# A change to a kernel

A Trainium2 kernel in raw Bass. Each change is traced through the code before it is run; then its result is given, and at the end why.

## The inputs

From the reference program:

~~~python
D_MODEL = 1024
BATCH = 1
SEQ = 1024
DEPTH = 1
HEAD_DIM = 64
ATTN_HEADS_PER_GROUP = 8
DILATED_GROUPS = ((128, 1), (512, 4), (2048, 16))
N_GROUPS = 3
ATTN_WIDTH = ATTN_HEADS_PER_GROUP * HEAD_DIM
N_ATTN_HEADS = N_GROUPS * ATTN_HEADS_PER_GROUP
QBLOCK = 128
N_BUCKETS = 32
MAX_DISTANCE = 2048
RWKV_HEADS = 8
RWKV_HEAD_SIZE = 64
RWKV_WIDTH = RWKV_HEADS * RWKV_HEAD_SIZE
DECAY_LORA = 64
AAA_LORA = 64
GN_EPS = 64e-5
RMS_EPS = 1e-6
QKV_COLS = 3 * N_GROUPS * ATTN_WIDTH
OFF_ATTN_GATE = QKV_COLS
OFF_RWKV = OFF_ATTN_GATE + ATTN_WIDTH
RWKV_SHIFT_COLS = 3 * RWKV_WIDTH + DECAY_LORA + AAA_LORA
OFF_RWKV_GATE = OFF_RWKV + RWKV_SHIFT_COLS
OFF_MERGE = OFF_RWKV_GATE + RWKV_WIDTH
IN_COLS = OFF_MERGE + 2 * D_MODEL
GRID_W = 64
CTX_LEN = 256
MLA_HEADS = 8
QK_NOPE = 64
QK_ROPE = 32
QK_DIM = QK_NOPE + QK_ROPE
V_DIM = 64
Q_LORA = 384
KV_LORA = 256
ROPE_THETA = 10000.0
Q_BLOCK = 128
F_GROUPS = 4
F_GROUP_DIM = 128
D_F = F_GROUPS * F_GROUP_DIM
OFF_Q = 0
def setup_inputs(seed=0):
    out = dict(first_inputs(seed))
    for name, value in second_inputs(seed + 1).items():
        if name != "x":
            out[name + "_2"] = value
    return out
def setup_inputs(seed=0):
    import zlib
    import numpy as np
    out = dict(_drawn_inputs(seed))
    spreads = {}
    factors = {'rwkv_w_up': 3.317,
     'rwkv_ln_b': 7.772,
     'ctx_2': 8.0,
     'c_ctx_2': 8.0,
     'b_mod_2': 6.295,
     'norm1_g_2': 8.0,
     'q_a_norm_g_2': 8.0,
     'kv_a_norm_g_2': 8.0,
     'w_q_up_2': 6.768,
     'q_norm_g_2': 8.0,
     'k_norm_g_2': 8.0,
     'norm2_g_2': 8.0}
    for name, (base, spread) in spreads.items():
        noise = np.random.default_rng([zlib.crc32(name.encode()), seed]).standard_normal(out[name].shape)
        drawn = base * np.exp(spread * noise) if base else spread * noise
        out[name] = __import__('jax').numpy.asarray(drawn.astype(out[name].dtype))
    for name, factor in factors.items():
        out[name] = (out[name] * factor).astype(out[name].dtype)
    return out
~~~

## The kernel

This version passes the check below. Parts that the changes do not touch are left out, as marked.

~~~python
import math
from contextlib import ExitStack
import numpy as np
import concourse.bass as bass
from concourse import mybir
F32 = mybir.dt.float32
F32R = mybir.dt.float32r
BF16 = mybir.dt.bfloat16
U32 = mybir.dt.uint32
ALU = mybir.AluOpType
ACT = mybir.ActivationFunctionType
X = mybir.AxisListType.X
# ... lines 13 to 90 left out
def build(nc, A, out):
# ... lines 92 to 135 left out
    with ctx:
# ... lines 137 to 450 left out
        def rwkv(hp):
# ... lines 452 to 476 left out
                      + [OFF_Z + m * P for m in range(4)] + [OFF_MERGE + m * P for m in range(16)])
            PIECES = len(starts)
            FIRST = 2 * RW
            def piece_load(sp, i):
                if i >= 2:
                    sp.wait_ge(S("st_hi"), i - 1)
                    sp.wait_ge(S("st_lo"), i - 1)
                sp.dma_start(raw[:, i % 2], wcols(w_in, starts[i], starts[i] + P)).then_inc(S(f"st_raw{i % 2}"), 16)
            def piece_high(act, i):
                if i >= PIECES:
                    return
                act.wait_ge(S(f"st_raw{i % 2}"), 16 * (i // 2 + 1))
                if i >= 3:
                    act.wait_ge(S("st_mm"), 2 * (i - 3) + 2)
                high(act, whi[:, i % 3], raw[:, i % 2]).then_inc(S("st_hi"), 1)
            def piece_low(dve, i):
                if i >= PIECES:
                    return
                dve.wait_ge(S("st_hi"), i + 1)
                low(dve, wlo[:, i % 3], raw[:, i % 2], whi[:, i % 3]).then_inc(S("st_lo"), 1)
            def blocks_in(sp, c):
                sp.wait_ge(S("rw_ldump"), 64 * (c + 1))
                for half in range(2):
                    for blk in range(4):
                        o = half * 64 + blk * SUB
                        sp.dma_start(lt[half * 64 + 16 * c:half * 64 + 16 * c + 16, blk, :, :],
                                     l_d[16 * c:16 * c + 16, o:o + SUB, o:o + SUB]).then_inc(S("rw_lin"), 16)
            unit = [0]
            def piece_products(pe, count, banks):
                for _i in range(count):
                    n, k = divmod(unit[0], KD)
                    unit[0] += 1
                    i, x = divmod(n, 2)
                    if k == 0:
                        if x == 0:
                            pe.wait_ge(S("st_hi"), i + 1)
                            pe.wait_ge(S("st_lo"), i + 1)
                        if n >= len(banks):
                            pe.wait_ge(S("st_ev"), n - len(banks) + 1)
                    mm = products(pe, ps[:, banks[n % len(banks)], :], (whi[:, i % 3, k, :], wlo[:, i % 3, k, :]),
                                  tuple(h[:, k, x * 512:(x + 1) * 512] for h in hp), k == 0, k == KD - 1)
                    if k == KD - 1:
                        mm.then_inc(S("st_mm"), 1)
            def gate_store(act, n):
                act.wait_ge(S("st_ev"), n + 1)
                act.dma_start(gates_d[:, n // 2 - RW, n % 2 * 512:(n % 2 + 1) * 512], zo[:, n % 2, :]
                              ).then_inc(S(f"st_out{n % 2}"), 16)
            def gate_evac(act, n, banks, split=True):
                act.wait_ge(S("st_mm"), n + 1)
                if n >= FIRST + 2:
                    act.wait_ge(S(f"st_out{n % 2}"), 16 * ((n - FIRST) // 2))
                act.activation(zo[:, n % 2, :], ps[:, banks[n % len(banks)], :],
                               ACT.Silu if n // 2 < RW + 8 else ACT.Sigmoid).then_inc(S("st_ev"), 1)
                if n not in (FIRST, 2 * EDGE[0], 2 * EDGE[1]):
                    gate_store(act, n - 1)
                if n % 2 and split:
                    piece_high(act, n // 2 + 3)
            line_stack = ExitStack()
            tab = sb(line_stack, "rel_tab", [33, 24])
            hot = sb(line_stack, "hot", [33, 3, 384])
            line = sb(line_stack, "line", [HEADS, 3, 384])
            def constants_in(sp):
                with nc.allow_non_contiguous_dma("per-channel vectors"):
                    for dst, src in ((ident[:, :], A["c_ident"]), (tab[0:32, :], A["rel_bias"]), (hot[:, :, :], A["c_hot"]),
                                     (gains[:, 0, :], vec(A["pre_norm_gain"][0]))):
                        sp.dma_start(dst, src).then_inc(S("c_in"), 16)
            def lines_out(sp):
                sp.wait_ge(S("at_line"), 1)
                sp.dma_start(line_d.rearrange("g h y -> h g y"), line[:, :, :]).then_inc(S("at_line_out"), 16)
            def lines_on_pe(pe):
                pe.wait_ge(S("c_in"), 64)
                pe.wait_ge(S("at_tab"), 1)
                for g in range(3):
                    mm = pe.matmul(ps[0:HEADS, g, 0:384], tab[:, g * HEADS:(g + 1) * HEADS], hot[:, g, :],
                                   start=True, stop=True)
                mm.then_inc(S("at_line_mm"), 1)
                pe.wait_ge(S("at_line"), 1)
            def lines_on_dve(dve):
                dve.memset(tab[32:33, :], MASKED).then_inc(S("at_tab"), 1)
                dve.wait_ge(S("c_in"), 64)
# ... lines 557 to 573 stand in the diff
                   head={"sp": {0: constants_in, 4: lines_out}, "pe": lines_on_pe, "dve": lines_on_dve})
            line_stack.close()
            wide = ExitStack()
            kv = sb(wide, "kv", [P, 8, T + 1])
            rl = sb(wide, "rl", [P, 5, T + 1])
            def place_of(c):
                return rl[:, c, :] if c < 4 else rl[:, 4, :] if c == 12 else kv[:, c - 4, :]
            MODS = 12
            with ExitStack() as st:
                diff = wraw[:, 2, :]
                cv = sb(st, "cv", [P, KD, 2])
                cz = sb(st, "cz", [P, KD, 32])
                bm = sb(st, "bm", [P, 6, KD])
                mw = sb(st, "mod_w", [P, 2, KD, 512])
                mr = wraw[:, 3, 0:512]
                sel = sb(st, "mod_sel", [P, 2])
                banks = (0, 1, 2, 3, 4, 5)
                block = st.enter_context(nc.Block())
                @block.sync
                def _(sp):
                    with nc.allow_non_contiguous_dma("per-channel vectors"):
                        sp.dma_start(cv[:, :, 0], vec(A["c_2"][0])).then_inc(S("mod_in"), 16)
                        sp.dma_start(cv[:, :, 1], vec(A["c_ctx_2"][0])).then_inc(S("mod_in"), 16)
                        sp.dma_start(bm[:, :, :], A["b_mod_2"][0].rearrange("(s k p) -> p s k", p=P, s=6)
                                     ).then_inc(S("mod_in"), 16)
                    for i in range(3, EDGE[0] + 4):
                        piece_load(sp, i)
                @block.gpsimd
                def _(gp):
                    for s_ in range(MODS):
                        if s_ >= 2:
                            gp.wait_ge(S("mod_mm"), s_ - 1)
                        gp.dma_start(mw[:, s_ % 2], wcols(A["w_mod_2"][0], 512 * s_, 512 * s_ + 512)
                                     ).then_inc(S(f"mod_w{s_ % 2}"), 16)
                    for g in range(3):
                        gp.dma_start(lines_d[g], bass.AP(tensor=line_d.tensor, offset=g * HEADS * 384,
                                                         ap=[[384, HEADS], [0, P], [1, 384]])
                                     ).then_inc(S("at_lines"), 16)
                @block.tensor
                def _(pe):
                    def mod_rows(s_):
                        pe.wait_ge(S(f"mod_w{s_ % 2}"), 16 * (s_ // 2 + 1))
                        pe.wait_ge(S("mod_c"), 1)
                        if s_:
                            pe.wait_ge(S("mod_r"), s_)
                        for k in range(KD):
                            q = 32 * (k % 4)
                            mm = pe.matmul(ps[q:q + 32, 6, :], cz[:, k, :], mw[:, s_ % 2, k, :],
                                           start=(k < 4), stop=(k >= 4))
                        mm.then_inc(S("mod_mm"), 1)
                    def mod_columns(s_):
                        pe.wait_ge(S("mod_r"), s_ + 1)
                        if s_:
                            pe.wait_ge(S("mod_ev"), s_)
                        else:
                            pe.wait_ge(S("mod_sel"), 1)
                        for c in range(4):
                            mm = pe.matmul(ps[:, 7, 2 * c:2 * c + 2], mr[:, c * P:(c + 1) * P], sel[:, :],
                                           start=True, stop=True)
                        mm.then_inc(S("mod_col"), 1)
                    for n in range(FIRST):
                        piece_products(pe, KD, banks)
                        s_ = n // 2
                        if n % 2 and s_ < MODS:
                            mod_rows(s_)
                        if n % 2 and s_:
                            mod_columns(s_ - 1)
                    piece_products(pe, 2 * KD, banks)
                @block.scalar
                def _(act):
# ... lines 644 to 649 stand in the diff
                        high(act, place_of(order[m])[:, 1 + x * 512:513 + x * 512], ps[:, banks[n % 6], :]
                             ).then_inc(S("st_ev"), 1)
                        if x:
                            piece_high(act, m + 3)
                            if m < MODS:
                                act.wait_ge(S("mod_mm"), m + 1)
                                if m:
                                    act.wait_ge(S("mod_col"), m)
                                high(act, mr[:, :], ps[:, 6, :]).then_inc(S("mod_r"), 1)
                    gate_evac(act, FIRST, banks)
                    gate_evac(act, FIRST + 1, banks, split=False)
                    gate_store(act, FIRST + 1)
                @block.vector
                def _(dve):
                    link = Link(dve, "dve_link")
                    dve.wait_ge(S("rw_c"), 16 * len(pairs))
                    dve.memset(cz[:, :, :], 0.0).then_inc(S("mod_zero"), 1)
                    dve.tensor_reduce(sel[:, :], ident[:, :].rearrange("p (j v) -> p v j", v=32)[:, 0:2, :], X, ALU.add
                                      ).then_inc(S("mod_sel"), 1)
# ... lines 669 to 674 stand in the diff
                        dve.wait_ge(S("st_ev"), 2 * m + 2)
                        link(dve.tensor_tensor(diff[:, :], piece[:, 0:T], piece[:, 1:T + 1], ALU.subtract))
                        link(dve.scalar_tensor_tensor(piece[:, 1:T + 1], diff[:, :], mix[:, order[m]:order[m] + 1],
                                                      piece[:, 1:T + 1], ALU.mult, ALU.add))
                        if m:
                            s_ = m - 1
                            dve.wait_ge(S("mod_col"), s_ + 1)
                            part, c = s_ // 2, 4 * (s_ % 2)
                            dve.tensor_tensor(modv[:, part, c:c + 4, :], ps[:, 7, 0:8].rearrange("p (c v) -> p c v", v=2),
                                              bm[:, part, c:c + 4].unsqueeze(2).to_broadcast([P, 4, 2]), ALU.add
                                              ).then_inc(S("mod_ev"), 1)
            with ExitStack() as st:
                def t_(n):
                    return sb(st, "rw_" + n, [P, T])
                sig, a, cs, csm, pi, kk, w1, w2 = map(t_, ["sig", "a", "cs", "csm", "pi", "kk", "w1", "w2"])
                ar0, bt = wraw[:, 2, :], wraw[:, 3, :]
                nr = sb(st, "rw_nr", [P, 2 * NT])
                half_ = sb(st, "rw_half", [P, 2 * NT])
                mask = sb(st, "rw_mask", [P, P])
                pr_, pp = sig, csm
                banks = (6, 7)
                two = lambda b: ps[:, b:b + 2, :].rearrange("p a b -> p (a b)")
                to_scan = lambda c, j: scan_d[:, :, c, j, :].rearrange("n p t -> p n t")
                by_tile = lambda ap: ap.rearrange("p (n t) -> p n t", t=P)
                block = st.enter_context(nc.Block())
                @block.sync
                def _(sp):
                    def dump(c, g):
                        sp.wait_ge(S("rw_lev"), 4 * c + 2 * g + 2)
                        for par in range(2):
                            at = (2 * c + par) * NT + 4 * g
                            sp.dma_start(l_d[at:at + 4].rearrange("n s t -> s n t"), lbuf[:, par]
                                         ).then_inc(S("rw_ldump"), 16)
                    sp.dma_start(mask[:, :], A["c_mask_ar"][:, 0:P]).then_inc(S("rw_min"), 16)
                    piece_load(sp, 18)
                    piece_load(sp, 19)
                    piece_load(sp, 20)
                    dump(0, 0)
                    dump(0, 1)
                    piece_load(sp, 21)
                    blocks_in(sp, 0)
                    piece_load(sp, 22)
                    piece_load(sp, 23)
                    dump(1, 0)
                    dump(1, 1)
                    piece_load(sp, 24)
                    blocks_in(sp, 1)
                    piece_load(sp, 25)
                    dump(2, 0)
                    dump(2, 1)
                    piece_load(sp, 26)
                    blocks_in(sp, 2)
                    piece_load(sp, 27)
                    dump(3, 0)
                    dump(3, 1)
                @block.tensor
                def _(pe):
                    def lower(c, g):
                        pe.wait_ge(S("rw_pool"), c + 1)
                        pe.wait_ge(S("rw_ar0"), c + 1)
                        if 2 * c + g:
                            pe.wait_ge(S("rw_lev"), 2 * (2 * c + g))
                        for j in range(4):
                            cut = slice((4 * g + j) * P, (4 * g + j + 1) * P)
                            for par in range(2):
                                rows = slice(64 * par, 64 * par + 64)
                                mm = pe.matmul(ps[:, 4 + par, j * P:(j + 1) * P], bt[rows, cut], ar0[rows, cut],
                                               start=True, stop=True)
                        mm.then_inc(S("rw_lmm"), 1)
                    pe.wait_ge(S("rw_tanh"), 1)
                    for c in range(4):
                        if c:
                            pe.wait_ge(S("rw_sig"), 2 * c)
                            pe.wait_ge(S("rw_tile"), c)
                        for hf in range(2):
                            cols = slice(1 + hf * 512, 513 + hf * 512)
                            pe.matmul(ps[:, hf, :], lora[0:64, c * P:(c + 1) * P], rl[0:64, 4, cols],
                                      start=True, stop=True)
                            mm = pe.matmul(ps[:, 2 + hf, :], lora[64:P, c * P:(c + 1) * P], rl[64:P, 4, cols],
                                           start=True, stop=True)
# ... lines 755 to 787 left out
                def _(act):
                    act.activation(rl[0:64, 4, 1:T + 1], rl[0:64, 4, 1:T + 1], ACT.Tanh).then_inc(S("rw_tanh"), 1)
                    piece_high(act, EDGE[0] + 2)
# ... lines 791 to 807 left out
                def _(dve):
# ... lines 809 to 819 left out
                    piece_low(dve, EDGE[0] + 2)
                    piece = EDGE[0] + 3
                    for c in range(4):
# ... lines 823 to 831 left out
                        if c:
                            piece_low(dve, piece)
# ... lines 834 to 861 left out
                        piece_low(dve, piece)
# ... lines 863 to 865 left out
                        if c % 2:
                            piece_low(dve, piece)
# ... lines 868 to 906 left out
            with ExitStack() as st:
# ... lines 908 to 945 left out
                def _(sp):
# ... lines 947 to 958 left out
                    for i in range(28, 31):
                        piece_load(sp, i)
# ... lines 961 to 966 left out
                    for i in range(31, 34):
                        piece_load(sp, i)
                    for tt in range(2, NT):
                        sp.wait_ge(S("rw_zmm"), 2 * tt - 2)
                        blocks(tt)
                        if 32 + tt < PIECES:
                            piece_load(sp, 32 + tt)
# ... lines 974 to 1142 left out
                def _(act):
# ... lines 1144 to 1148 left out
                    piece_high(act, EDGE[1] + 2)
# ... lines 1150 to 1182 left out
                def _(dve):
                    link = Link(dve, "dve_link")
                    piece = [EDGE[1] + 3]
                    def lows(upto):
                        while (piece[0] - 2) * 2 * KD <= upto:
                            piece_low(dve, piece[0])
                            piece[0] += 1
                    piece_low(dve, EDGE[1] + 2)
# ... lines 1191 to 2625 left out
~~~

## The check

Each version is built for the chip and then run in the instruction-level simulator with its race detector on. The run must end, and the outputs must be finite and agree with the reference within bounds. A version can fail by a data race, a semaphore race, a deadlock, NaN or inf, wrong values, a read of memory that it has not written, or a refusal by the build. The simulator fills memory that was never written with NaN and refuses most reads of bytes that still belong to an earlier tile.

## Change 1, to the kernel above

~~~diff
--- before.py
+++ after.py
@@ -557,17 +557,18 @@
                 dve.wait_ge(S("at_line_mm"), 1)
                 dve.tensor_copy(line[:, :, :], ps[0:HEADS, 0:3, 0:384]).then_inc(S("at_line"), 1)
             def first_loads(sp):
-                for i in range(3):
+                for i in range(2):
                     piece_load(sp, i)
                 with nc.allow_non_contiguous_dma("per-channel vectors"):
                     for dst, src in pairs:
                         sp.dma_start(dst, src).then_inc(S("rw_c"), 16)
+                piece_load(sp, 2)
                 sp.wait_ge(S("at_line_out"), 16)
             def first_highs(act):
-                for i in range(3):
+                for i in range(2):
                     piece_high(act, i)
             def first_lows(dve):
-                for i in range(3):
+                for i in range(2):
                     piece_low(dve, i)
             norm_T([(x_rows, gains[:, 0, :], None)], hp, tag="n1",
                    tail={"sp": first_loads, "act": first_highs, "dve": first_lows},
@@ -644,6 +645,7 @@
                     act.wait_ge(S("mod_in"), 48)
                     act.wait_ge(S("mod_zero"), 1)
                     act.activation(cz[:, :, 0:2], cv[:, :, :], ACT.Silu).then_inc(S("mod_c"), 1)
+                    piece_high(act, 2)
                     for n in range(FIRST):
                         m, x = divmod(n, 2)
                         act.wait_ge(S("st_mm"), n + 1)
@@ -669,6 +671,7 @@
                     dve.memset(rl[:, :, 0:1], 0.0)
                     link(dve.memset(kv[:, :, 0:1], 0.0))
                     link(dve.tensor_scalar(vecs[:, 7, :], vecs[:, 3, :], -1.0, 1.0, ALU.mult, ALU.add))
+                    piece_low(dve, 2)
                     for m in range(RW):
                         piece = place_of(order[m])
                         piece_low(dve, m + 3)
~~~

### Trace

1. The diff, hunk by hunk.
 - `first_loads`: loads pieces 0 and 1, then `pairs` (semaphore `rw_c`), then piece 2 into `raw[:, 0]` (`st_raw0`).
 - `first_highs`: only pieces 0 and 1; touches `whi` and `st_hi`.
 - `first_lows`: only pieces 0 and 1; touches `wlo` and `st_lo`.
 - Scalar, next block: `piece_high(act, 2)` after the `mod_c` activation; touches `whi[:, 2]`, `raw[:, 0]`, `st_raw0`, `st_hi`.
 - Vector, next block: `piece_low(dve, 2)` before the `RW` loop; touches `wlo[:, 2]`, `st_lo`.

2. Loads. Pieces 0 and 1 have no wait and fill `raw[:, 0]` and `raw[:, 1]`. Piece 2 waits `st_hi >= 1` and `st_lo >= 1`. Both still come from piece 0 in the first block, so the SP queue is released there. The low of piece 0 is the last reader of `raw[:, 0]`, and its increment precedes the overwrite. `sp.wait_ge(S("at_line_out"), 16)` remains last, so `line` is still read out before `line_stack.close()`.

3. Does moving `pairs` ahead of piece 2 disturb `rw_c`? The vector engine waits `16 * len(pairs)`, the full total. The same number of increments arrives, with one fewer wait ahead of them.

4. Can piece 2's load be in flight when the first block ends, and who then orders its reader? `piece_high(act, 2)` waits `st_raw0 >= 16 * (2 // 2 + 1) = 32`. Load 0 gave 16 and load 2 gives 16. The Trainium skill's DMA page states that only the full count means all data landed. Load 2 is issued after `st_hi >= 1`, hence after the scalar engine passed its wait for 16, so the two transfers' increments cannot mix. Load 4, the next on `st_raw0`, needs `st_hi >= 3`, that is after piece 2's high. The count of 32 has only one meaning.

5. Scalar queue, opening: `mod_in >= 48`, `mod_zero >= 1`, the `mod_c` activation, then piece 2. With `i = 2` the `st_mm` wait is skipped; `whi[:, 2]` has no earlier piece, so no product reads it. `mod_in` comes from the SP queue ahead of its piece loads; `mod_zero` comes from the vector engine's first memset, behind `rw_c`. Neither depends on piece 2. The activation writes `cz`, the new instruction writes `whi`; no operand is shared.

6. Vector queue: the memsets, the reduce and the linked operations come before `piece_low(dve, 2)`, which waits `st_hi >= 3`. That high follows the wait on `st_raw0`, so the low's read of `raw[:, 0]` is covered too. `wlo[:, 2]` is first written here. The linked operations touch `kv` and `vecs`, and the memset before them `rl`, not the low's operands. The loop then begins with `piece_low(dve, 3)`, waiting `st_hi >= 4`; `st_lo` goes 2, 3, 4 in piece order.

7. SP queue, second block: load 3 needs `st_hi >= 2` and `st_lo >= 2`, already given in the first block. Load 4 needs 3 and 3, from the new places. Load 17 (the third block begins at 18) needs 16, on the same count as before.

8. Is there a cycle through the tensor engine? Units n = 0 and 1 need piece 0 only. `mod_rows(0)` needs `mod_c`, issued before piece 2's high, so that is free. Units 2 and 3 need piece 1. `mod_rows(1)` needs `mod_r >= 1`: the scalar engine at m = 0 evacuates n = 0 and 1, runs `piece_high(act, 3)` with `st_raw1 >= 32` and `st_mm >= 2`, then `mod_mm >= 1`. All are reachable, since load 3 is already free. `mod_columns(0)` needs `mod_r >= 1` and `mod_sel`. Unit 4 needs `st_hi >= 3` and `st_lo >= 3`; both producers stand ahead of their loops and wait on nothing from unit 4. No cycle closes.

9. Middle and last trips. At m = 2, `piece_high(act, 5)` reuses `whi[:, 2]` and waits `st_mm >= 6`, after both units of piece 2. `piece_low(dve, 5)` follows through `st_hi >= 6`, protecting `wlo[:, 2]`. At the last m the call is `piece_high(act, RW + 2)`, unchanged, so the totals carried into later blocks match.

10. Do the other buffers collide? `diff` is `wraw[:, 2, :]` and `mr` is `wraw[:, 3, 0:512]`. How `raw`, `whi` and `wlo` are allocated is left out; but pieces 3 to 5 use all their slots in this same block beside `diff` and `mr`, so piece 2 adds no new pairing of bytes.

11. The new instructions are existing helpers with existing operand forms, and no allocation is added. The riskiest access is the scalar read of `raw[:, 0]` across the block boundary, closed by `act.wait_ge(S(f"st_raw{i % 2}"), 16 * (i // 2 + 1))`. No printed line leads to a failure, so the forecast is a pass.

Verdict before the run: it passes the check (chance of passing: 95 in 100).

### Result

The version passed the check. It also gave the right result on a Trainium2 chip.

## Why change 1 passed

A near version deadlocked:

~~~text
DeadlockException: Deadlock detected!
simulate(): machine quiescent with 47 timeline(s) still parked — deadlock:
  core 0 I-1406: parked on SemWait { wait: SyncWait { sync_type: semaphore, id: 138, ant_name: Some("mod_zero"), wait_mode: sem_ge_imm, wait_value: Some(1), wait_reg: None }, receive_overhead_ns: 8 }
  core 0 I-1546: parked on SemWait { wait: SyncWait { sync_type: semaphore, id: 113, ant_name: Some("st_hi"), wait_mode: sem_ge_imm, wait_value: Some(3), wait_reg: None }, receive_overhead_ns: 7 }
[cut]
~~~

From that version to this one:

~~~diff
--- before.py
+++ after.py
@@ -665,5 +665,4 @@
                 def _(dve):
                     link = Link(dve, "dve_link")
-                    piece_low(dve, 2)
                     dve.wait_ge(S("rw_c"), 16 * len(pairs))
                     dve.memset(cz[:, :, :], 0.0).then_inc(S("mod_zero"), 1)
@@ -673,4 +672,5 @@
                     link(dve.memset(kv[:, :, 0:1], 0.0))
                     link(dve.tensor_scalar(vecs[:, 7, :], vecs[:, 3, :], -1.0, 1.0, ALU.mult, ALU.add))
+                    piece_low(dve, 2)
                     for m in range(RW):
                         piece = place_of(order[m])
~~~

The change moves piece 2's high and low into the next block, and the order of each queue decides whether that can run. The scalar queue has `act.wait_ge(S("mod_zero"), 1)` ahead of `piece_high(act, 2)`, and that high is what brings `st_hi` to 3. `piece_low(dve, 2)` waits `st_hi >= 3`. In this version the vector queue reaches it only after `dve.memset(cz[:, :, :], 0.0).then_inc(S("mod_zero"), 1)`. The memset waits only for `rw_c`, whose loads are issued before piece 2's load, so no cycle closes.

The near version put `piece_low(dve, 2)` ahead of that memset. The vector queue then waited for a high that stood behind `mod_zero` on the scalar queue, while `mod_zero` stood behind that low. The message fits: I-1406 is parked on `mod_zero >= 1`, which in the printed code only the scalar queue waits for. I-1546 is parked on `st_hi >= 3`, likely the vector low; load 4 on the sync queue waits for the same value, and the list is cut.

The rule comes from the code: a queue must issue what another needs to reach an increment before it waits for that increment. The run on the chip passed as well.

The trace in hindsight. The forecast was right. Step 5 decided it: `mod_zero` comes "behind `rw_c`" and does not depend on piece 2, and step 6 places the memset before the low. Together they rule out the cycle that the near version met. Step 3 miscounts: it says "one fewer wait" ahead of the `pairs` loads, but `piece_load(sp, 2)` holds two waits, on `st_hi` and on `st_lo`; its conclusion about `rw_c` stands. Recounted: 32 on `st_raw0`, 6 on `st_mm` for piece 5, 16 for load 17 and `RW + 2` at the last trip all hold. Step 10 rested on the left-out allocations of `raw`, `whi`, `wlo` and `wraw`, and step 2 on the body of `norm_T`, also left out. The pass settles both doubts for the simulator, and the chip gave the right result too.

To carry over. When a producer and its consumer on two engines move together into a later block, list the waits already at the head of each queue, and check that neither new wait stands ahead of an increment that the other queue needs first.
